# A change to a kernel

A Trainium2 kernel in Tile for eight cores. Each change is traced through the code before it is run; then its result is given, and at the end why.

## The inputs

From the reference program:

~~~python
D_MODEL = 2048
BATCH = 1
SEQ = 256
DEPTH = 1
ATTN_HEADS = 8
ATTN_HEAD_DIM = 128
MOBA_BLOCK = 256
MOBA_TOPK = 3
MOBA_Q_CHUNK = 64
REL_BUCKETS = 32
REL_MAX_DIST = 128
RET_HEADS = 8
RET_KEY_DIM = 128
RET_VAL_DIM = 256
RET_CHUNK = 128
ROPE_BASE = 10000.0
FFN_DIM = 5632
CONV_WIDTH = 3
EPS = 1e-6
ATTN_WIDTH = ATTN_HEADS * ATTN_HEAD_DIM
RET_QK_WIDTH = RET_HEADS * RET_KEY_DIM
RET_V_WIDTH = RET_HEADS * RET_VAL_DIM
IN_SPLITS = (ATTN_WIDTH, ATTN_WIDTH, ATTN_WIDTH, RET_QK_WIDTH, RET_QK_WIDTH,
             RET_V_WIDTH, RET_V_WIDTH, D_MODEL, D_MODEL)
IN_WIDTH = sum(IN_SPLITS)
N_MOD = 6
kernel_name = "hybrid_moba_retention_block"
_drawn_inputs = setup_float32
def setup_float32(seed: int = 0) -> dict:
    key = jax.random.key(0)
    ks = jax.random.split(key, 18)
    f32 = jnp.float32
    L = DEPTH
    def nrm(k, shape, scale):
        return jax.random.normal(k, shape, f32) * scale
    return {
        "x": nrm(ks[0], (BATCH, SEQ, D_MODEL), 1.0),
        "c": nrm(ks[1], (BATCH, D_MODEL), 1.0),
        "w_ada": nrm(ks[2], (L, D_MODEL, N_MOD * D_MODEL), D_MODEL ** -0.5),
        "b_ada": nrm(ks[3], (L, N_MOD * D_MODEL), 0.01),
        "norm1_g": 1.0 + nrm(ks[4], (L, D_MODEL), 0.02),
        "w_in": nrm(ks[5], (L, D_MODEL, IN_WIDTH), D_MODEL ** -0.5),
        "q_norm_g": 1.0 + nrm(ks[6], (L, ATTN_HEAD_DIM), 0.02),
        "k_norm_g": 1.0 + nrm(ks[7], (L, ATTN_HEAD_DIM), 0.02),
        "rel_bias": nrm(ks[8], (REL_BUCKETS, ATTN_HEADS), 0.3),
        "ret_norm_g": 1.0 + nrm(ks[9], (L, RET_V_WIDTH), 0.02),
        "w_attn_br": nrm(ks[10], (L, ATTN_WIDTH, D_MODEL), ATTN_WIDTH ** -0.5),
        "w_ret_br": nrm(ks[11], (L, RET_V_WIDTH, D_MODEL), RET_V_WIDTH ** -0.5),
        "w_o": nrm(ks[12], (L, D_MODEL, D_MODEL), D_MODEL ** -0.5),
        "norm2_g": 1.0 + nrm(ks[13], (L, D_MODEL), 0.02),
        "w_up": nrm(ks[14], (L, D_MODEL, 2 * FFN_DIM), D_MODEL ** -0.5),
        "conv_w": nrm(ks[15], (L, CONV_WIDTH, 2 * FFN_DIM), CONV_WIDTH ** -0.5),
        "conv_b": nrm(ks[16], (L, 2 * FFN_DIM), 0.01),
        "w_down": nrm(ks[17], (L, FFN_DIM, D_MODEL), FFN_DIM ** -0.5),
    }
def setup_float32(seed=0):
    import zlib
    import numpy as np
    out = dict(_drawn_inputs(seed))
    spreads = {}
    factors = {'b_ada': 3.424,
     'norm1_g': 5.321,
     'q_norm_g': 8.0,
     'k_norm_g': 8.0,
     'rel_bias': 10.779,
     'ret_norm_g': 8.0,
     'norm2_g': 14.28,
     'conv_b': 33.289}
    for name, (base, spread) in spreads.items():
        noise = np.random.default_rng([zlib.crc32(name.encode()), seed]).standard_normal(out[name].shape)
        drawn = base * np.exp(spread * noise) if base else spread * noise
        out[name] = __import__('jax').numpy.asarray(drawn.astype(out[name].dtype))
    for name, factor in factors.items():
        out[name] = (out[name] * factor).astype(out[name].dtype)
    return out
def setup_inputs():
    return {k: jnp.asarray(v).astype(jnp.bfloat16) for k, v in setup_float32(0).items()}
~~~

## The kernel

This version passes the check below.

~~~python
import math
import numpy as np
import ml_dtypes
import concourse.bass as bass
from concourse import mybir
BF = mybir.dt.bfloat16
F32 = mybir.dt.float32
ALU = mybir.AluOpType
ACT = mybir.ActivationFunctionType
AX = mybir.AxisListType
D = 2048
S = 256
KT = D // 128
FFN = 5632
FC = FFN // 8
EPS = 1e-6
GROUPS = [list(range(8))]
ALL8 = ("core_a", "core_b", "hbm")
def input_shard_spec():
    return {
        "x": (None, None, ALL8),
        "norm1_g": (None, ALL8),
        "norm2_g": (None, ALL8),
        "ret_norm_g": (None, ALL8),
        "rel_bias": (None, ALL8),
        "w_attn_br": (None, None, ALL8),
        "w_ret_br": (None, None, ALL8),
        "w_o": (None, None, ALL8),
        "w_down": (None, ALL8, None),
    }
def _bucket(n):
    n = np.maximum(np.asarray(n), 0)
    nf = np.maximum(n, 1).astype(np.float32)
    large = 16 + (np.log(nf / np.float32(16)) / np.float32(math.log(8.0)) * np.float32(16)).astype(np.int32)
    return np.where(n < 16, n, np.minimum(large, 31))
def _tables():
    onehot = np.zeros((33, 383), np.float32)
    for m in range(383):
        d = 255 - m
        if d >= 0:
            onehot[_bucket(d), m] = 1.0
        else:
            onehot[32, m] = 1.0
    half = 64
    freqs = np.power(np.float32(10000.0), -np.arange(half, dtype=np.float32) / half)
    ang = np.arange(S, dtype=np.float32)[None, :] * freqs[:, None]
    cos = np.concatenate([np.cos(ang), np.cos(ang)], 0)
    sin = np.concatenate([np.sin(ang), -np.sin(ang)], 0)
    rope = np.stack([cos, sin], 1)
    dec = np.zeros((8, 128, 256), np.float64)
    p = np.arange(128)[:, None]
    c = np.arange(256)[None, :]
    for h in range(8):
        g = 1.0 - 2.0 ** (-5.0 - h)
        dec[h] = np.where(c >= p, g ** np.maximum(c - p, 0), 0.0) * 128.0**-0.5
    eye = np.stack([np.eye(128), np.eye(128)[::-1]], 1)
    b = ml_dtypes.bfloat16
    return (onehot.astype(b), rope.astype(b), dec.astype(np.float32), eye.astype(b))
def kernel(tc, ins, outs):
    nc = tc.nc
    out = outs[0]
    onehot_np, rope_np, dec_np, eye_np = _tables()
    onehot_d = nc.inline_tensor(onehot_np, "onehot_tab")
    rope_d = nc.inline_tensor(rope_np, "rope_tab")
    dec_d = nc.inline_tensor(dec_np, "dec_tab")
    eye_d = nc.inline_tensor(eye_np, "eye_tab")
    ext_d = nc.dram_tensor("bias_ext", [1, 384], BF)
    V, A, T, G, SP = nc.vector, nc.scalar, nc.tensor, nc.gpsimd, nc.sync
    DI = mybir.DependencyInfo(mybir.DependencyClass.Sync, mybir.DependencyReason.DATA)
    pid = SP.partition_id()
    import contextlib
    with contextlib.ExitStack() as es:
        cst = es.enter_context(tc.sbuf_pool(name="cst", bufs=1))
        wp = es.enter_context(tc.sbuf_pool(name="wp", bufs=1))
        sb = es.enter_context(tc.sbuf_pool(name="sb", bufs=1))
        pa = es.enter_context(tc.psum_pool(name="pa", bufs=1))
        ssa = sb.tile([128, 8, 2], F32, name="ssa")
        hT8 = sb.tile([128, 8, 512], BF, name="hT8")
        eva = sb.tile([128, 8, 256], BF, name="eva")
        evr = sb.tile([128, 8, 512], BF, name="evr")
        ev3s = [sb.tile([128, 8, 256], BF, name=f"ev3_{h}") for h in range(2)]
        ev4 = sb.tile([128, 8, 2, 260], BF, name="ev4")
        cc = es.enter_context(tc.collective(
            replica_groups=GROUPS, shared_outs=[t[:] for t in (ssa, hT8, eva, evr, *ev3s, ev4)], sems=15))
        free_sems = list(cc.sems)
        es.enter_context(tc.manual_schedule())
        def psum(tag, dt=F32):
            bufs = {"acc": 5, "tr": 2, "mv": 1}[tag]
            return pa.tile([128, 2048 // (2 if dt == BF else 4)], dt, tag=tag, bufs=bufs, name=tag)
        def xchg(dst, src, **kw):
            sem = free_sems.pop(0)
            cc.remote_dma_broadcast_einops(dst, src, remote_sem=sem, **kw)
            cc.wait_inc(sem, 16, acquire=[dst])
        chain = []
        def wload1(dst, src, depth=3):
            d = SP.dma_start(out=dst, in_=src)
            if len(chain) >= depth:
                tc.add_manual_dep(d.ins, chain[-depth].ins.name, DI, reason="bounded queue")
            chain.append(d)
            return d
        def wload(dst, src, parts=2, depth=3, gate=None):
            n = dst.shape[1]
            for a in range(0, n, n // parts):
                d = wload1(dst[:, a:a + n // parts, :], src[:, a:a + n // parts, :], depth)
                if gate is not None:
                    tc.add_manual_dep(d.ins, gate.ins.name, DI, reason="exchange first")
                    gate = None
        w8 = lambda name, shape=(KT, 256): wp.tile([128, *shape], BF, tag="w8", bufs=8, name=name)
        kview = lambda ap: ap.rearrange("(k p) n -> p k n", p=128)
        win = ins["w_in"]
        wup = ins["w_up"]
        ada = {}
        def adaload(sec, **kw):
            ada[sec] = w8(f"ada{sec}")
            wload(ada[sec][:], kview(ins["w_ada"][0, :, bass.ds(pid * 256 + sec * 2048, 256)]), **kw)
        def winload(dst, col, n, **kw):
            wload(dst, kview(win[0, :, bass.ds(pid * n + col, n)]), **kw)
        rowsC = cst.tile([16, 128], BF, name="rowsC")
        rowsP = cst.tile([20, 128], BF, name="rowsP")
        rowsB = cst.tile([44, 128], BF, name="rowsB")
        xs = sb.tile([128, 2, 256], BF, name="xs")
        A.dma_start(out=xs[:], in_=ins["x"].rearrange("o (h p) n -> p (o h) n", p=128))
        eye = cst.tile([128, 2, 128], BF, name="eye")
        G.dma_start(out=eye[:], in_=eye_d[:, :, :])
        ident = eye[:, 0, :]
        anti = eye[:, 1, :]
        A.dma_start(out=rowsC[:], in_=ins["c"].rearrange("o (r p) -> (o r) p", p=128))
        mhalf = cst.tile([128, 4], F32, name="mhalf")
        V.memset(mhalf[:], -0.5)
        warm = cst.tile([128, 2], F32, name="warm")
        A.activation(warm[:], mhalf[:, 0:2], ACT.Tanh)
        for a, n, nm in ((12, 2, "norm1_g"), (14, 2, "norm2_g"), (16, 2, "ret_norm_g"), (18, 1, "q_norm_g"),
                         (19, 1, "k_norm_g")):
            A.dma_start(out=rowsP[a:a + n, :], in_=ins[nm].rearrange("o (r p) -> (o r) p", p=128))
        adaload(1)
        SP.dma_start(out=rowsP[0:12, :],
                     in_=ins["b_ada"].rearrange("o (s n) -> (o s) n", s=6)[:, bass.ds(pid * 256, 256)]
                     .rearrange("s (j p) -> s j p", p=128))
        adaload(0)
        relc = cst.tile([33, 1], BF, name="relc")
        V.memset(relc[32:33, :], -1.0e30)
        onehot = cst.tile([33, 383], BF, name="onehot")
        rope = cst.tile([128, 2, 256], BF, name="rope")
        dec = cst.tile([128, 256], F32, name="dec")
        acts = [sb.tile([128, 256], BF, name=f"act{i}") for i in range(6)]
        V.memset(acts[5][64:128, :], 0.0)
        onesb = cst.tile([128, 1], BF, name="onesb")
        V.memset(onesb[:], 1.0)
        onesf = cst.tile([128, 128], F32, name="onesf")
        V.memset(onesf[:], 1.0)
        ss0 = sb.tile([128, 2], F32, name="ss0")
        junk = sb.tile([128, 256], BF, name="junk")
        for h in range(2):
            V.scalar_tensor_tensor(junk[:], xs[:, h, :], 1.0, xs[:, h, :], ALU.mult, ALU.mult,
                                   accum_out=ss0[:, h:h + 1])
        xchg(ssa[:], ss0[:], repeat="R p f -> S p R f")
        G.dma_start(out=relc[0:32, :], in_=ins["rel_bias"][:, :])
        G.dma_start(out=onehot[:], in_=onehot_d[:, :])
        wsec = {}
        def secload(nm, col, **kw):
            wsec[nm] = w8("w" + nm)
            winload(wsec[nm][:], col, 256, **kw)
        secload("ga", 9216)
        pt = psum("tr", BF)
        T.transpose(pt[:, 0:16], rowsC[:], ident[0:16, 0:16])
        colC = cst.tile([128, 16], F32, name="colC")
        V.tensor_copy(colC[:], pt[:, 0:16])
        th = sb.tile([128, 16], F32, name="th")
        A.activation(th[:], colC[:], ACT.Tanh, scale=0.5)
        pxr = psum("tr", BF)
        for h in range(2):
            for j in range(2):
                T.transpose(pxr[:, j * 256 + h * 128:j * 256 + h * 128 + 128], xs[:, h, j * 128:(j + 1) * 128], ident)
        xT = sb.tile([128, 2, 256], BF, name="xT")
        V.tensor_copy(xT[:].rearrange("p a b -> p (a b)"), pxr[:, 0:512])
        sc = sb.tile([128, 16], F32, name="sc")
        V.scalar_tensor_tensor(sc[:], th[:], 1.0, colC[:], ALU.add, ALU.mult)
        csil = sb.tile([128, 16], BF, name="csil")
        V.tensor_scalar(csil[:], sc[:], 0.5, None, ALU.mult)
        mod = sb.tile([128, 6, 2], F32, name="mod")
        def modmm(sec):
            pm = psum("mv")
            for kk in range(0, KT, 8):
                for j in range(2):
                    for k in range(kk, kk + 8):
                        T.matmul(pm[:, j:j + 1], lhsT=ada[sec][:, k, j * 128:(j + 1) * 128], rhs=csil[:, k:k + 1],
                                 start=k == 0 and j == 0, stop=k == KT - 1 and j == 1)
            return pm
        def modadd(sec, pm):
            V.tensor_tensor(mod[:, sec, :], pm[:, 0:2], b_adac[:, sec, :], ALU.add)
        rs1 = sb.tile([128, 2], F32, name="rs1")
        V.tensor_reduce(rs1[:], ssa[:].rearrange("p r h -> p h r"), op=ALU.add, axis=AX.X)
        V.tensor_scalar(rs1[:], rs1[:], 1.0 / D, EPS, ALU.mult, ALU.add)
        rstd1 = sb.tile([128, 2], F32, name="rstd1")
        G.tensor_tensor(rstd1[:], rs1[:], mhalf[:, 0:2], ALU.pow)
        xn = sb.tile([128, 2, 256], BF, name="xn")
        for h in range(2):
            V.tensor_scalar(xn[:, h, :], xs[:, h, :], rstd1[:, h:h + 1], None, ALU.mult)
        pm1 = modmm(1)
        pt2 = psum("tr", BF)
        T.transpose(pt2[:, 0:20], rowsP[:], ident[0:20, 0:20])
        colA = cst.tile([128, 20], F32, name="colA")
        V.tensor_copy(colA[:], pt2[:, 0:20])
        b_adac = colA[:, 0:12].rearrange("p (s j) -> p s j", j=2)
        g1c, g2c, grc = colA[:, 12:14], colA[:, 14:16], colA[:, 16:18]
        modadd(1, pm1)
        A1 = sb.tile([128, 2], F32, name="A1")
        V.scalar_tensor_tensor(A1[:], mod[:, 1, :], 1.0, g1c, ALU.add, ALU.mult)
        pxn = psum("tr", BF)
        for h in range(2):
            for j in range(2):
                T.transpose(pxn[:, j * 256 + h * 128:j * 256 + h * 128 + 128], xn[:, h, j * 128:(j + 1) * 128], ident)
        pm0 = modmm(0)
        modadd(0, pm0)
        hown = sb.tile([128, 2, 256], BF, name="hown")
        for j in range(2):
            ho = V.tensor_scalar(hown[:, j, :], pxn[:, j * 256:(j + 1) * 256], A1[:, j:j + 1], mod[:, 0, j:j + 1],
                                 ALU.mult, ALU.add)
            xchg(hT8[:, :, j * 256:(j + 1) * 256], hown[:, j, :], repeat="R p f -> S p R f")
        hT = hT8[:].rearrange("p r (j t) -> p (r j) t", j=2)
        KO = list(range(0, KT, 2)) + list(range(1, KT, 2))
        pe = psum("mv")
        T.matmul(pe[0:1, 0:383], lhsT=relc[:], rhs=onehot[:], start=True, stop=True)
        extr = sb.tile([1, 384], BF, name="extr")
        V.tensor_copy(extr[:, 0:383], pe[0:1, 0:383])
        G.dma_start(out=rope[:], in_=rope_d[:, :, :])
        G.dma_start(out=ext_d[:, 0:383], in_=extr[:, 0:383])
        biasT = cst.tile([128, 256], BF, name="biasT")
        G.dma_start(out=biasT[:], in_=bass.AP(ext_d, 0, [[1, 128], [1, 256]]))
        wqk = w8("wqk")
        for i in range(2):
            winload(wqk[:, :, i * 128:(i + 1) * 128], 1024 * i, 128, gate=ho if i == 0 else None)
        wv = wp.tile([128, KT, 128], BF, name="wv")
        winload(wv[:], 2048, 128)
        cw = ins["conv_w"][0]
        for base, nt, src in ((0, 3, cw), (33, 1, ins["conv_b"])):
            for half in range(2):
                b0 = base + half * 5 * nt
                SP.dma_start(out=rowsB[b0:b0 + 5 * nt, :],
                             in_=src[:, bass.ds(pid * FC + half * FFN, 640)].rearrange("o (r p) -> o r p", p=128))
                SP.dma_start(out=rowsB[base + 10 * nt:base + 11 * nt, half * 64:half * 64 + 64],
                             in_=src[:, bass.ds(pid * FC + half * FFN + 640, 64)])
        SP.dma_start(out=dec[:], in_=dec_d[bass.ds(pid, 1), :, :].rearrange("o p c -> p (o c)"))
        wqk2 = w8("wqk2")
        for i in range(2):
            winload(wqk2[:, :, i * 128:(i + 1) * 128], 3072 + 1024 * i, 128)
        secload("vr", 5120)
        secload("gr", 7168, parts=4)
        secload("gb", 11264, parts=4)
        watt = wp.tile([128, 8, 256], BF, name="watt")
        wload(watt[:], kview(ins["w_attn_br"][0]), parts=2)
        wret = w8("wret")
        wload(wret[:], kview(ins["w_ret_br"][0]), parts=4)
        adaload(2, parts=4)
        wo = w8("wo")
        wload(wo[:], kview(ins["w_o"][0]), parts=4)
        adaload(4, parts=4)
        adaload(3, parts=4)
        up0 = []
        for half in range(2):
            t = w8(f"up0{half}")
            wload(t[:], kview(wup[0, :, bass.ds(pid * FC + half * FFN, 256)]), parts=4)
            up0.append(t)
        up1 = wp.tile([128, KT, 2, 448], BF, name="up1")
        for a in range(0, KT, 4):
            for half in range(2):
                wload1(up1[:, a:a + 4, half, :], kview(wup[0, :, bass.ds(pid * FC + half * FFN + 256, 448)])[:, a:a + 4, :])
        wd = []
        for kt in range(0, 6, 2):
            t = w8(f"wd{kt}", (2, D))
            for i in range(2):
                rows = 128 if kt + i < 5 else 64
                wload1(t[0:rows, i, :], ins["w_down"][0, (kt + i) * 128:(kt + i) * 128 + rows, :])
                wd.append(t[:, i, :])
        adaload(5)
        def proj_t(nm):
            p = psum("acc")
            for ks in (KO[:8], KO[8:]):
                for j in range(2):
                    for k in ks:
                        T.matmul(p[:, j * 256:(j + 1) * 256], lhsT=wsec[nm][:, k, j * 128:(j + 1) * 128],
                                 rhs=hT[:, k, :], start=k == 0 and j == 0, stop=k == KT - 1 and j == 1)
            return p
        def gate_tanh(nm):
            p = proj_t(nm)
            t = sb.tile([128, 2, 256], BF, name="t" + nm)
            A.activation(t[:].rearrange("p a b -> p (a b)"), p[:], ACT.Tanh, scale=0.5)
            return t
        tga = gate_tanh("ga")
        pqk = psum("acc")
        ss = sb.tile([128, 4], F32, name="ss")
        for h in range(2):
            for k in range(KT):
                T.matmul(pqk[:, h * 256:(h + 1) * 256], lhsT=hT[:, k, h * 128:(h + 1) * 128], rhs=wqk[:, k, :],
                         start=k == 0, stop=k == KT - 1)
            for qk in range(2):
                A.activation(junk[:, 0:128], pqk[:, h * 256 + qk * 128:h * 256 + qk * 128 + 128], ACT.Square,
                             accum_out=ss[:, h * 2 + qk:h * 2 + qk + 1])
        ssm = sb.tile([128, 4], F32, name="ssm")
        V.tensor_scalar(ssm[:], ss[:], 1.0 / 128, EPS, ALU.mult, ALU.add)
        rqk = sb.tile([128, 4], F32, name="rqk")
        G.tensor_tensor(rqk[:], ssm[:], mhalf[:], ALU.pow)
        qkn = sb.tile([128, 2, 2, 128], BF, name="qkn")
        for h in range(2):
            for qk in range(2):
                V.tensor_scalar(qkn[:, qk, h, :], pqk[:, h * 256 + qk * 128:h * 256 + qk * 128 + 128],
                                rqk[:, h * 2 + qk:h * 2 + qk + 1], None, ALU.mult)
        pva = psum("acc")
        for h in range(2):
            for k in range(KT):
                T.matmul(pva[:, h * 128:(h + 1) * 128], lhsT=hT[:, k, h * 128:(h + 1) * 128], rhs=wv[:, k, :],
                         start=k == 0, stop=k == KT - 1)
        vA = sb.tile([128, 2, 128], BF, name="vA")
        V.tensor_copy(vA[:].rearrange("p a b -> p (a b)"), pva[:, 0:256])
        pr = psum("acc")
        for qk in range(2):
            for k in range(KT):
                T.matmul(pr[:, qk * 256:(qk + 1) * 256], lhsT=wqk2[:, k, qk * 128:(qk + 1) * 128], rhs=hT[:, k, :],
                         start=k == 0, stop=k == KT - 1)
            if qk == 0:
                pq = psum("tr", BF)
                for i in range(2):
                    for h in range(2):
                        T.transpose(pq[:, i * 256 + h * 128:i * 256 + h * 128 + 128], qkn[:, i, h, :], ident)
        qT = sb.tile([128, 256], BF, name="qT")
        kTt = sb.tile([128, 256], BF, name="kTt")
        V.tensor_scalar(qT[:], pq[:, 0:256], colA[:, 18:19], None, ALU.mult)
        V.tensor_scalar(kTt[:], pq[:, 256:512], colA[:, 19:20], 128.0**-0.5, ALU.mult, ALU.mult)
        ps = psum("acc")
        s0, s1 = ps[:, 0:128], ps[:, 128:384]
        T.matmul(s0, lhsT=qT[:, 0:128], rhs=kTt[:, 0:128], start=True, stop=False)
        T.matmul(s0, lhsT=anti, rhs=biasT[:, 128:256], start=False, stop=True)
        T.matmul(s1, lhsT=qT[:, 128:256], rhs=kTt[:, :], start=True, stop=False)
        T.matmul(s1, lhsT=anti, rhs=biasT[:, 0:256], start=False, stop=True)
        nmx = sb.tile([128, 2], F32, name="nmx")
        sm = sb.tile([128, 2], F32, name="sm")
        pe_ = sb.tile([128, 384], F32, name="pexp")
        pn = sb.tile([128, 384], BF, name="pn")
        rsm = sb.tile([128, 2], F32, name="rsm")
        for h, (a, b) in enumerate(((0, 128), (128, 384))):
            V.tensor_reduce(nmx[:, h:h + 1], ps[:, a:b], op=ALU.max, axis=AX.X, negate=True)
            A.activation(pe_[:, a:b], ps[:, a:b], ACT.Exp, bias=nmx[:, h:h + 1], accum_out=sm[:, h:h + 1])
        qkr = sb.tile([128, 2, 256], BF, name="qkr")
        for qk in range(2):
            src = pr[:, qk * 256:(qk + 1) * 256]
            t1 = sb.tile([128, 256], F32, tag="t1", bufs=1, name="t1")
            t2 = sb.tile([128, 256], F32, tag="t2", bufs=1, name="t2")
            V.tensor_tensor(t1[:], src, rope[:, 0, :], ALU.mult)
            V.tensor_tensor(t2[0:64, :], src[64:128, :], rope[64:128, 1, :], ALU.mult)
            V.tensor_tensor(t2[64:128, :], src[0:64, :], rope[0:64, 1, :], ALU.mult)
            V.tensor_tensor(qkr[:, qk, :], t1[:], t2[:], ALU.add)
            if qk == 0:
                V.reciprocal(rsm[:], sm[:])
                for h, (a, b) in enumerate(((0, 128), (128, 384))):
                    V.tensor_scalar(pn[:, a:b], pe_[:, a:b], rsm[:, h:h + 1], None, ALU.mult)
        pv = psum("acc")
        for h in range(2):
            for k in range(KT):
                T.matmul(pv[:, h * 256:(h + 1) * 256], lhsT=hT[:, k, h * 128:(h + 1) * 128], rhs=wsec["vr"][:, k, :],
                         start=k == 0, stop=k == KT - 1)
        vR = sb.tile([128, 512], BF, name="vR")
        A.copy(vR[:], pv[:, :])
        pp = psum("tr", BF)
        for i in range(3):
            T.transpose(pp[:, i * 128:(i + 1) * 128], pn[:, i * 128:(i + 1) * 128], ident)
        pT = sb.tile([128, 384], BF, name="pT")
        V.tensor_copy(pT[:], pp[:, 0:384])
        pz = psum("acc")
        T.matmul(pz[:, 0:256], lhsT=qkr[:, 1, 0:128], rhs=qkr[:, 0, :], start=True, stop=True)
        T.matmul(pz[:, 256:384], lhsT=qkr[:, 1, 128:256], rhs=qkr[:, 0, 128:256], start=True, stop=True)
        sd = sb.tile([128, 384], BF, name="sd")
        V.tensor_tensor(sd[:, 0:256], pz[:, 0:256], dec[:], ALU.mult)
        V.tensor_tensor(sd[:, 256:384], pz[:, 256:384], dec[:, 0:128], ALU.mult)
        pg = psum("acc")
        def gr_mm(j):
            for k in range(KT):
                T.matmul(pg[:, j * 256:(j + 1) * 256], lhsT=wsec["gr"][:, k, j * 128:(j + 1) * 128], rhs=hT[:, k, :],
                         start=k == 0, stop=k == KT - 1)
        po = psum("acc")
        T.matmul(po[:, 0:128], lhsT=vA[:, 0, :], rhs=pT[:, 0:128], start=True, stop=True)
        T.matmul(po[:, 128:256], lhsT=vA[:, 0, :], rhs=pT[:, 128:256], start=True, stop=False)
        T.matmul(po[:, 128:256], lhsT=vA[:, 1, :], rhs=pT[:, 256:384], start=False, stop=True)
        mya = sb.tile([128, 256], BF, name="mya")
        A.copy(mya[:], po[:, 0:256])
        xchg(eva[:], mya[:], repeat="R p f -> S p R f")
        py = psum("acc")
        T.matmul(py[:, 0:256], lhsT=sd[:, 0:128], rhs=vR[:, 0:256], start=True, stop=True)
        T.matmul(py[:, 256:512], lhsT=sd[:, 128:256], rhs=vR[:, 0:256], start=True, stop=False)
        T.matmul(py[:, 256:512], lhsT=sd[:, 256:384], rhs=vR[:, 256:512], start=False, stop=True)
        st = sb.tile([128, 2, 6], F32, name="st")
        mv = sb.tile([128, 2, 2], F32, name="mv_")
        for h in range(2):
            V.bn_stats(st[:, h, :], py[:, h * 256:(h + 1) * 256])
            V.bn_aggr(mv[:, h, :], st[:, h, :])
        ve = sb.tile([128, 2], F32, name="ve")
        V.tensor_scalar(ve[:], mv[:, :, 1], EPS, None, ALU.add)
        rsr = sb.tile([128, 2], F32, name="rsr")
        G.tensor_tensor(rsr[:], ve[:], mhalf[:, 0:2], ALU.pow)
        gr_mm(0)
        tg = sb.tile([128, 512], BF, name="tg")
        sg = sb.tile([128, 512], BF, name="sg")
        A.activation(tg[:, 0:256], pg[:, 0:256], ACT.Tanh, scale=0.5)
        zr = sb.tile([128, 2, 256], BF, name="zr")
        for h in range(2):
            V.tensor_scalar(zr[:, h, :], py[:, h * 256:(h + 1) * 256], mv[:, h, 0:1], rsr[:, h:h + 1],
                            ALU.subtract, ALU.mult)
        V.scalar_tensor_tensor(sg[:, 0:256], tg[:, 0:256], 1.0, pg[:, 0:256], ALU.add, ALU.mult)
        gr_mm(1)
        A.activation(tg[:, 256:512], pg[:, 256:512], ACT.Tanh, scale=0.5)
        grh = sb.tile([128, 2], F32, name="grh")
        V.tensor_scalar(grh[:], grc, 0.5, None, ALU.mult)
        pzt = psum("tr", BF)
        for j in range(2):
            for h in range(2):
                T.transpose(pzt[:, j * 256 + h * 128:j * 256 + h * 128 + 128], zr[:, h, j * 128:(j + 1) * 128], ident)
        myr = sb.tile([128, 2, 256], BF, name="myr")
        V.scalar_tensor_tensor(myr[:, 0, :], pzt[:, 0:256], grh[:, 0:1], sg[:, 0:256], ALU.mult, ALU.mult)
        V.scalar_tensor_tensor(sg[:, 256:512], tg[:, 256:512], 1.0, pg[:, 256:512], ALU.add, ALU.mult)
        V.scalar_tensor_tensor(myr[:, 1, :], pzt[:, 256:512], grh[:, 1:2], sg[:, 256:512], ALU.mult, ALU.mult)
        xchg(evr[:], myr[:].rearrange("p a b -> p (a b)"), repeat="R p f -> S p R f")
        tgb = gate_tanh("gb")
        A.activation(warm[:], mhalf[:, 0:2], ACT.Silu)
        x1T = sb.tile([128, 2, 256], F32, name="x1T")
        x1b = sb.tile([128, 2, 256], BF, name="x1b")
        pba = psum("acc")
        for j in range(2):
            for r in range(8):
                T.matmul(pba[:, j * 256:(j + 1) * 256], lhsT=watt[:, r, j * 128:(j + 1) * 128], rhs=eva[:, r, :],
                         start=r == 0, stop=r == 7)
        u1 = sb.tile([128, 2, 256], F32, name="u1")
        V.scalar_tensor_tensor(u1[:], tga[:], 1.0, pba[:].rearrange("p (j t) -> p j t", j=2), ALU.add, ALU.mult)
        for h in range(2):
            hs = slice(h * 128, (h + 1) * 128)
            pb = psum("acc")
            for j in range(2):
                for k in range(KT):
                    o = 256 * (k % 2) + h * 128
                    T.matmul(pb[:, j * 128:j * 128 + 128], lhsT=wret[:, k, j * 128:(j + 1) * 128],
                             rhs=evr[:, k // 2, o:o + 128], start=k == 0, stop=k == KT - 1)
            u2 = sb.tile([128, 2, 128], F32, tag="u2", bufs=2, name="u2")
            V.scalar_tensor_tensor(u2[:], tgb[:, :, hs], 1.0, pb[:, 0:256].rearrange("p (j t) -> p j t", j=2),
                                   ALU.add, ALU.mult)
            m3 = sb.tile([128, 2, 128], BF, tag="m3", bufs=2, name="m3")
            V.tensor_tensor(m3[:], u1[:, :, hs], u2[:], ALU.add)
            xchg(ev3s[h][:], m3[:].rearrange("p a b -> p (a b)"), repeat="R p f -> S p R f")
        modadd(2, modmm(2))
        gate1h = sb.tile([128, 2], F32, name="gate1h")
        V.tensor_scalar(gate1h[:], mod[:, 2, :], 0.5, None, ALU.mult)
        ptb = psum("tr", BF)
        T.transpose(ptb[:, 0:44], rowsB[:], ident[0:44, 0:44])
        cv = cst.tile([128, 4, 11], F32, name="cv")
        wsum = cst.tile([128, 11], F32, name="wsum")
        A2 = sb.tile([128, 2], F32, name="A2")
        for h in range(2):
            hs = slice(h * 128, (h + 1) * 128)
            p = psum("acc")
            for j in range(2):
                for k in range(KT):
                    T.matmul(p[:, j * 128:j * 128 + 128], lhsT=wo[:, k, j * 128:(j + 1) * 128],
                             rhs=ev3s[h][:, k // 2, (k % 2) * 128:(k % 2) * 128 + 128], start=k == 0, stop=k == KT - 1)
            m4 = sb.tile([128, 260], BF, tag="m4", bufs=2, name="m4")
            sq = sb.tile([128, 2, 128], BF, tag="sq", bufs=2, name="sq")
            for j in range(2):
                V.scalar_tensor_tensor(x1T[:, j, hs], p[:, j * 128:j * 128 + 128], gate1h[:, j:j + 1], xT[:, j, hs],
                                       ALU.mult, ALU.add)
                A.activation(sq[:, j, :], x1T[:, j, hs], ACT.Square)
            if h == 0:
                modadd(4, modmm(4))
                V.scalar_tensor_tensor(A2[:], mod[:, 4, :], 1.0, g2c, ALU.add, ALU.mult)
            for j in range(2):
                V.tensor_scalar(m4[:, j * 129:j * 129 + 128], x1T[:, j, hs], A2[:, j:j + 1], None, ALU.mult)
            pss = psum("mv")
            for j in range(2):
                T.matmul(pss[:, 0:1], lhsT=sq[:, j, :], rhs=onesb[:], start=j == 0, stop=j == 1)
            V.tensor_copy(m4[:, 258:260].bitcast(F32), pss[:, 0:1])
            if h == 0:
                modadd(3, modmm(3))
            for j in range(2):
                V.tensor_copy(m4[:, j * 129 + 128:j * 129 + 129], mod[:, 3, j:j + 1])
            xchg(ev4[:, :, h, :].bitcast(F32), m4[:].bitcast(F32), repeat="R p f -> S p R f")
            G.tensor_copy(x1b[:, :, hs], x1T[:, :, hs])
            if h == 0:
                V.tensor_copy(cv[:, 0:3, 0:5], ptb[:, 0:15].rearrange("p (a b) -> p a b", a=3))
                V.tensor_copy(cv[:, 0:3, 5:10], ptb[:, 15:30].rearrange("p (a b) -> p a b", a=3))
                V.tensor_copy(cv[:, 0:3, 10], ptb[:, 30:33])
                V.tensor_copy(cv[:, 3, :], ptb[:, 33:44])
                V.tensor_tensor(wsum[:], cv[:, 0, :], cv[:, 1, :], ALU.add)
                V.tensor_tensor(wsum[:], wsum[:], cv[:, 2, :], ALU.add)
        wmix = wp.tile([128, KT, 128], BF, name="wmix")
        def up_w(ti, k):
            if ti == 10:
                return wmix[:, k, :]
            part, c = divmod(ti, 5)
            if c < 2:
                return up0[part][:, k, c * 128:(c + 1) * 128]
            return up1[:, k, part, (c - 2) * 128:(c - 1) * 128]
        rb = sb.tile([128, 2, 128], F32, name="rb")
        def rstd2(h):
            tot = sb.tile([128, 1], F32, tag="tot", bufs=2, name="tot")
            V.tensor_reduce(tot[:], ev4[:, :, h, 258:260].bitcast(F32).rearrange("p r o -> p (r o)"),
                            op=ALU.add, axis=AX.X)
            V.tensor_scalar(tot[:], tot[:], 1.0 / D, EPS, ALU.mult, ALU.add)
            rst = sb.tile([128, 1], F32, tag="rst", bufs=2, name="rst")
            G.tensor_tensor(rst[:], tot[:], mhalf[:, 0:1], ALU.pow)
            dg = sb.tile([128, 128], F32, tag="dg", bufs=2, name="dg")
            V.tensor_scalar(dg[:], ident, rst[:, 0:1], None, ALU.mult)
            return dg
        def rstd2b(h, dg):
            prb = psum("mv")
            T.matmul(prb[:, 0:128], lhsT=onesf[:], rhs=dg[:], start=True, stop=True)
            A.copy(rb[:, h, :], prb[:, 0:128])
        def up_mm(p, ti, hs):
            n = 129 * len(hs)
            o0 = 129 * hs[0]
            for k in range(KT):
                o = (k % 2) * 129
                T.matmul(p[:, o0:o0 + n], lhsT=up_w(ti, k), rhs=ev4[:, k // 2, hs[0]:hs[-1] + 1, o:o + 129],
                         start=k == 0, stop=k == KT - 1)
        stage = {}
        def evac(ti, p):
            pv2 = p[:, 0:258].rearrange("p (h t) -> p h t", h=2)
            u = sb.tile([128, 258], BF, tag="ub", bufs=4, name="ub")
            cbt = sb.tile([128, 1], F32, tag="cbt", bufs=4, name="cbt")
            V.tensor_scalar(u[:, 0:2], p[:, 128:129].to_broadcast([128, 2]), -1.0, None, ALU.mult)
            V.scalar_tensor_tensor(cbt[:], p[:, 128:129], wsum[:, ti:ti + 1], cv[:, 3, ti:ti + 1], ALU.mult, ALU.add)
            V.tensor_tensor(u[:, 2:258].rearrange("p (h t) -> p h t", h=2), pv2[:, :, 0:128], rb[:], ALU.mult)
            a1 = sb.tile([128, 256], F32, tag="a1", bufs=4, name="a1")
            A.activation(a1[:], u[:, 2:258], ACT.Identity, bias=cbt[:], scale=cv[:, 2, ti:ti + 1])
            stage[ti] = (u, a1)
        def tap1(ti):
            u, a1 = stage[ti]
            a2 = sb.tile([128, 256], F32, tag="a2", bufs=4, name="a2")
            V.scalar_tensor_tensor(a2[:], u[:, 1:257], cv[:, 1, ti:ti + 1], a1[:], ALU.mult, ALU.add)
            stage[ti] = (u, a2)
        def tap0(ti):
            u, a2 = stage[ti]
            a3 = sb.tile([128, 256], F32, tag="a3", bufs=4, name="a3")
            V.scalar_tensor_tensor(a3[:], u[:, 0:256], cv[:, 0, ti:ti + 1], a2[:], ALU.mult, ALU.add)
            stage[ti] = a3
            if ti >= 5:
                sgt = sb.tile([128, 256], F32, tag="sgt", bufs=2, name="sgt")
                src, dst = (a3[:], sgt[:]) if ti < 10 else (a3[64:128, :], sgt[0:64, :])
                A.activation(dst, src, ACT.Silu)
                stage["s", ti] = dst
        def prod(ti):
            if ti < 5:
                return
            if ti < 10:
                V.tensor_tensor(acts[ti - 5][:], stage[ti - 5][:], stage["s", ti], ALU.mult)
            else:
                V.tensor_tensor(acts[5][0:64, :], stage[10][0:64, :], stage["s", ti], ALU.mult)
        fifo = []
        def step(ti=None, p=None):
            fifo.append(ti)
            n = len(fifo)
            for lag, f in ((3, prod), (2, tap0), (1, tap1)):
                if n > lag and fifo[n - 1 - lag] is not None:
                    f(fifo[n - 1 - lag])
            if ti is not None:
                evac(ti, p)
        dg2 = sb.tile([128, 2, 128], BF, name="dg2")
        ev5 = [eva[:, :, 0:128], eva[:, :, 128:256], evr[:, :, 0:128], evr[:, :, 128:256]]
        def down(h, j):
            hs = slice(h * 128, (h + 1) * 128)
            P = ev3s[h][:].rearrange("p a b -> p (a b)")[:, j * 1024:(j + 1) * 1024]
            for q in range(2):
                p = psum("acc")
                for i in range(4):
                    nt = (q * 4 + i) * 2 + j
                    for kt in range(6):
                        T.matmul(p[:, i * 128:(i + 1) * 128], lhsT=wd[kt][:, nt * 128:(nt + 1) * 128],
                                 rhs=acts[kt][:, hs], start=kt == 0, stop=kt == 5)
                if q % 2:
                    A.copy(P[:, 512:1024], p[:])
                else:
                    V.tensor_copy(P[:, 0:512], p[:])
            xchg(ev5[2 * h + j], P, rearrange="R p (S f) -> S p R f")
        m6s = [sb.tile([128, 256], BF, name=f"m6_{h}") for h in range(2)]
        def total(h, j):
            hs = slice(h * 128, (h + 1) * 128)
            js = slice(j * 128, (j + 1) * 128)
            pf = psum("acc")
            T.matmul(pf[:, 0:128], lhsT=x1b[:, j, hs], rhs=ident, start=True, stop=False)
            for s in range(8):
                T.matmul(pf[:, 0:128], lhsT=ev5[2 * h + j][:, s, :], rhs=dg2[:, j, :], start=False, stop=s == 7)
            V.tensor_copy(m6s[h][:, js], pf[:, 0:128])
        def finish(h):
            hs = slice(h * 128, (h + 1) * 128)
            ev6 = hT8[:, :, h * 256:(h + 1) * 256]
            xchg(ev6, m6s[h][:], repeat="R p f -> S p R f")
            SP.dma_start(out=out[0, hs, :].rearrange("t (r n) -> t r n", r=8), in_=ev6)
        order = [0, 5, 1, 6, 2, 7, 3, 8, 4, 9, 10]
        first = [psum("acc") for _ in range(4)]
        up_mm(first[0], order[0], [0])
        dgs = rstd2(0)
        up_mm(first[1], order[1], [0])
        rstd2b(0, dgs)
        up_mm(first[2], order[2], [0])
        up_mm(first[3], order[3], [0])
        dgs = rstd2(1)
        G.tensor_copy(wmix[:].rearrange("p k (a n) -> p k a n", a=2), up1[:, :, :, 384:448])
        G.memset(wd[5][64:128, :], 0.0)
        for i, ti in enumerate(order):
            if i < 4:
                up_mm(first[i], ti, [1])
                if i == 0:
                    rstd2b(1, dgs)
                step(ti, first[i])
            else:
                p = psum("acc")
                up_mm(p, ti, [0, 1])
                step(ti, p)
        pm5 = modmm(5)
        for _ in range(3):
            step()
        modadd(5, pm5)
        for j in range(2):
            V.tensor_scalar(dg2[:, j, :], ident, mod[:, 5, j:j + 1], None, ALU.mult)
        down(0, 0)
        down(0, 1)
        down(1, 0)
        total(0, 0)
        total(0, 1)
        finish(0)
        down(1, 1)
        total(1, 0)
        total(1, 1)
        finish(1)
~~~

## The check

Each version is built for the chip and then run in the instruction-level simulator with its race detector on. The run must end, and the outputs must be finite and agree with the reference within bounds. A version can fail by a data race, a semaphore race, a deadlock, NaN or inf, wrong values, a read of memory that it has not written, or a refusal by the build. The simulator fills memory that was never written with NaN and refuses most reads of bytes that still belong to an earlier tile. Tile gives a tile its slot at its first write; tiles of one tag take their slots in the order in which the code first writes them, while other ready work may be reordered; a deadlock over slots is found when the kernel is built.

## Change 1, to the kernel above

~~~diff
--- before.py
+++ after.py
@@ -251,16 +251,17 @@
         wload(watt[:], kview(ins["w_attn_br"][0]), parts=2)
         wret = w8("wret")
         wload(wret[:], kview(ins["w_ret_br"][0]), parts=4)
-        adaload(2, parts=4)
         wo = w8("wo")
-        wload(wo[:], kview(ins["w_o"][0]), parts=4)
-        adaload(4, parts=4)
-        adaload(3, parts=4)
+        wload(wo[:], kview(ins["w_o"][0]), parts=4, depth=4)
+        adaload(2, parts=4, depth=4)
+        adaload(4, parts=4, depth=4)
         up0 = []
         for half in range(2):
             t = w8(f"up0{half}")
-            wload(t[:], kview(wup[0, :, bass.ds(pid * FC + half * FFN, 256)]), parts=4)
+            wload(t[:], kview(wup[0, :, bass.ds(pid * FC + half * FFN, 256)]), parts=4, depth=4)
             up0.append(t)
+            if half == 0:
+                adaload(3, parts=4, depth=4)
         up1 = wp.tile([128, KT, 2, 448], BF, name="up1")
         for a in range(0, KT, 4):
             for half in range(2):
@@ -371,11 +372,12 @@
         sd = sb.tile([128, 384], BF, name="sd")
         V.tensor_tensor(sd[:, 0:256], pz[:, 0:256], dec[:], ALU.mult)
         V.tensor_tensor(sd[:, 256:384], pz[:, 256:384], dec[:, 0:128], ALU.mult)
-        pg = psum("acc")
         def gr_mm(j):
+            pg = psum("acc")
             for k in range(KT):
-                T.matmul(pg[:, j * 256:(j + 1) * 256], lhsT=wsec["gr"][:, k, j * 128:(j + 1) * 128], rhs=hT[:, k, :],
+                T.matmul(pg[:, 0:256], lhsT=wsec["gr"][:, k, j * 128:(j + 1) * 128], rhs=hT[:, k, :],
                          start=k == 0, stop=k == KT - 1)
+            return pg
         po = psum("acc")
         T.matmul(po[:, 0:128], lhsT=vA[:, 0, :], rhs=pT[:, 0:128], start=True, stop=True)
         T.matmul(po[:, 128:256], lhsT=vA[:, 0, :], rhs=pT[:, 128:256], start=True, stop=False)
@@ -396,17 +398,17 @@
         V.tensor_scalar(ve[:], mv[:, :, 1], EPS, None, ALU.add)
         rsr = sb.tile([128, 2], F32, name="rsr")
         G.tensor_tensor(rsr[:], ve[:], mhalf[:, 0:2], ALU.pow)
-        gr_mm(0)
+        pg0 = gr_mm(0)
         tg = sb.tile([128, 512], BF, name="tg")
         sg = sb.tile([128, 512], BF, name="sg")
-        A.activation(tg[:, 0:256], pg[:, 0:256], ACT.Tanh, scale=0.5)
+        A.activation(tg[:, 0:256], pg0[:, 0:256], ACT.Tanh, scale=0.5)
         zr = sb.tile([128, 2, 256], BF, name="zr")
         for h in range(2):
             V.tensor_scalar(zr[:, h, :], py[:, h * 256:(h + 1) * 256], mv[:, h, 0:1], rsr[:, h:h + 1],
                             ALU.subtract, ALU.mult)
-        V.scalar_tensor_tensor(sg[:, 0:256], tg[:, 0:256], 1.0, pg[:, 0:256], ALU.add, ALU.mult)
-        gr_mm(1)
-        A.activation(tg[:, 256:512], pg[:, 256:512], ACT.Tanh, scale=0.5)
+        V.scalar_tensor_tensor(sg[:, 0:256], tg[:, 0:256], 1.0, pg0[:, 0:256], ALU.add, ALU.mult)
+        pg1 = gr_mm(1)
+        A.activation(tg[:, 256:512], pg1[:, 0:256], ACT.Tanh, scale=0.5)
         grh = sb.tile([128, 2], F32, name="grh")
         V.tensor_scalar(grh[:], grc, 0.5, None, ALU.mult)
         pzt = psum("tr", BF)
@@ -415,7 +417,7 @@
                 T.transpose(pzt[:, j * 256 + h * 128:j * 256 + h * 128 + 128], zr[:, h, j * 128:(j + 1) * 128], ident)
         myr = sb.tile([128, 2, 256], BF, name="myr")
         V.scalar_tensor_tensor(myr[:, 0, :], pzt[:, 0:256], grh[:, 0:1], sg[:, 0:256], ALU.mult, ALU.mult)
-        V.scalar_tensor_tensor(sg[:, 256:512], tg[:, 256:512], 1.0, pg[:, 256:512], ALU.add, ALU.mult)
+        V.scalar_tensor_tensor(sg[:, 256:512], tg[:, 256:512], 1.0, pg1[:, 0:256], ALU.add, ALU.mult)
         V.scalar_tensor_tensor(myr[:, 1, :], pzt[:, 256:512], grh[:, 1:2], sg[:, 256:512], ALU.mult, ALU.mult)
         xchg(evr[:], myr[:].rearrange("p a b -> p (a b)"), repeat="R p f -> S p R f")
         tgb = gate_tanh("gb")
@@ -443,49 +445,64 @@
             m3 = sb.tile([128, 2, 128], BF, tag="m3", bufs=2, name="m3")
             V.tensor_tensor(m3[:], u1[:, :, hs], u2[:], ALU.add)
             xchg(ev3s[h][:], m3[:].rearrange("p a b -> p (a b)"), repeat="R p f -> S p R f")
-        modadd(2, modmm(2))
-        gate1h = sb.tile([128, 2], F32, name="gate1h")
-        V.tensor_scalar(gate1h[:], mod[:, 2, :], 0.5, None, ALU.mult)
         ptb = psum("tr", BF)
         T.transpose(ptb[:, 0:44], rowsB[:], ident[0:44, 0:44])
         cv = cst.tile([128, 4, 11], F32, name="cv")
         wsum = cst.tile([128, 11], F32, name="wsum")
+        V.tensor_copy(cv[:, 0:3, 0:5], ptb[:, 0:15].rearrange("p (a b) -> p a b", a=3))
+        V.tensor_copy(cv[:, 0:3, 5:10], ptb[:, 15:30].rearrange("p (a b) -> p a b", a=3))
+        V.tensor_copy(cv[:, 0:3, 10], ptb[:, 30:33])
+        V.tensor_copy(cv[:, 3, :], ptb[:, 33:44])
+        V.tensor_tensor(wsum[:], cv[:, 0, :], cv[:, 1, :], ALU.add)
+        V.tensor_tensor(wsum[:], wsum[:], cv[:, 2, :], ALU.add)
+        gate1h = sb.tile([128, 2], F32, name="gate1h")
         A2 = sb.tile([128, 2], F32, name="A2")
-        for h in range(2):
-            hs = slice(h * 128, (h + 1) * 128)
+        m4s = [sb.tile([128, 260], BF, name=f"m4_{h}") for h in range(2)]
+        for j in range(2):
+            V.memset(m4s[0][:, j * 129 + 128:j * 129 + 129], 0.0)
+        def wo_mm(h):
             p = psum("acc")
             for j in range(2):
                 for k in range(KT):
                     T.matmul(p[:, j * 128:j * 128 + 128], lhsT=wo[:, k, j * 128:(j + 1) * 128],
                              rhs=ev3s[h][:, k // 2, (k % 2) * 128:(k % 2) * 128 + 128], start=k == 0, stop=k == KT - 1)
-            m4 = sb.tile([128, 260], BF, tag="m4", bufs=2, name="m4")
+            return p
+        def x1_half(h, p):
+            hs = slice(h * 128, (h + 1) * 128)
             sq = sb.tile([128, 2, 128], BF, tag="sq", bufs=2, name="sq")
             for j in range(2):
                 V.scalar_tensor_tensor(x1T[:, j, hs], p[:, j * 128:j * 128 + 128], gate1h[:, j:j + 1], xT[:, j, hs],
                                        ALU.mult, ALU.add)
                 A.activation(sq[:, j, :], x1T[:, j, hs], ACT.Square)
-            if h == 0:
-                modadd(4, modmm(4))
-                V.scalar_tensor_tensor(A2[:], mod[:, 4, :], 1.0, g2c, ALU.add, ALU.mult)
-            for j in range(2):
-                V.tensor_scalar(m4[:, j * 129:j * 129 + 128], x1T[:, j, hs], A2[:, j:j + 1], None, ALU.mult)
+            return sq
+        def ss_mm(sq):
             pss = psum("mv")
             for j in range(2):
                 T.matmul(pss[:, 0:1], lhsT=sq[:, j, :], rhs=onesb[:], start=j == 0, stop=j == 1)
-            V.tensor_copy(m4[:, 258:260].bitcast(F32), pss[:, 0:1])
-            if h == 0:
-                modadd(3, modmm(3))
+            return pss
+        def z_half(h, pss):
+            hs = slice(h * 128, (h + 1) * 128)
+            V.tensor_copy(m4s[h][:, 258:260].bitcast(F32), pss[:, 0:1])
             for j in range(2):
-                V.tensor_copy(m4[:, j * 129 + 128:j * 129 + 129], mod[:, 3, j:j + 1])
-            xchg(ev4[:, :, h, :].bitcast(F32), m4[:].bitcast(F32), repeat="R p f -> S p R f")
-            G.tensor_copy(x1b[:, :, hs], x1T[:, :, hs])
-            if h == 0:
-                V.tensor_copy(cv[:, 0:3, 0:5], ptb[:, 0:15].rearrange("p (a b) -> p a b", a=3))
-                V.tensor_copy(cv[:, 0:3, 5:10], ptb[:, 15:30].rearrange("p (a b) -> p a b", a=3))
-                V.tensor_copy(cv[:, 0:3, 10], ptb[:, 30:33])
-                V.tensor_copy(cv[:, 3, :], ptb[:, 33:44])
-                V.tensor_tensor(wsum[:], cv[:, 0, :], cv[:, 1, :], ALU.add)
-                V.tensor_tensor(wsum[:], wsum[:], cv[:, 2, :], ALU.add)
+                V.tensor_scalar(m4s[h][:, j * 129:j * 129 + 128], x1T[:, j, hs], A2[:, j:j + 1], None, ALU.mult)
+        def send4(h):
+            xchg(ev4[:, :, h, :].bitcast(F32), m4s[h][:].bitcast(F32), repeat="R p f -> S p R f")
+        po0 = wo_mm(0)
+        pm2 = modmm(2)
+        modadd(2, pm2)
+        V.tensor_scalar(gate1h[:], mod[:, 2, :], 0.5, None, ALU.mult)
+        sq0 = x1_half(0, po0)
+        po1 = wo_mm(1)
+        pss0 = ss_mm(sq0)
+        sq1 = x1_half(1, po1)
+        pm4 = modmm(4)
+        modadd(4, pm4)
+        V.scalar_tensor_tensor(A2[:], mod[:, 4, :], 1.0, g2c, ALU.add, ALU.mult)
+        z_half(0, pss0)
+        send4(0)
+        pss1 = ss_mm(sq1)
+        z_half(1, pss1)
+        G.tensor_copy(x1b[:], x1T[:])
         wmix = wp.tile([128, KT, 128], BF, name="wmix")
         def up_w(ti, k):
             if ti == 10:
@@ -521,8 +538,8 @@
             pv2 = p[:, 0:258].rearrange("p (h t) -> p h t", h=2)
             u = sb.tile([128, 258], BF, tag="ub", bufs=4, name="ub")
             cbt = sb.tile([128, 1], F32, tag="cbt", bufs=4, name="cbt")
-            V.tensor_scalar(u[:, 0:2], p[:, 128:129].to_broadcast([128, 2]), -1.0, None, ALU.mult)
-            V.scalar_tensor_tensor(cbt[:], p[:, 128:129], wsum[:, ti:ti + 1], cv[:, 3, ti:ti + 1], ALU.mult, ALU.add)
+            V.tensor_scalar(u[:, 0:2], p[:, 257:258].to_broadcast([128, 2]), -1.0, None, ALU.mult)
+            V.scalar_tensor_tensor(cbt[:], p[:, 257:258], wsum[:, ti:ti + 1], cv[:, 3, ti:ti + 1], ALU.mult, ALU.add)
             V.tensor_tensor(u[:, 2:258].rearrange("p (h t) -> p h t", h=2), pv2[:, :, 0:128], rb[:], ALU.mult)
             a1 = sb.tile([128, 256], F32, tag="a1", bufs=4, name="a1")
             A.activation(a1[:], u[:, 2:258], ACT.Identity, bias=cbt[:], scale=cv[:, 2, ti:ti + 1])
@@ -563,17 +580,16 @@
         def down(h, j):
             hs = slice(h * 128, (h + 1) * 128)
             P = ev3s[h][:].rearrange("p a b -> p (a b)")[:, j * 1024:(j + 1) * 1024]
-            for q in range(2):
-                p = psum("acc")
-                for i in range(4):
-                    nt = (q * 4 + i) * 2 + j
-                    for kt in range(6):
-                        T.matmul(p[:, i * 128:(i + 1) * 128], lhsT=wd[kt][:, nt * 128:(nt + 1) * 128],
-                                 rhs=acts[kt][:, hs], start=kt == 0, stop=kt == 5)
-                if q % 2:
-                    A.copy(P[:, 512:1024], p[:])
-                else:
-                    V.tensor_copy(P[:, 0:512], p[:])
+            ps = [psum("acc") for _ in range(2)]
+            for kts in (range(0, 4), range(4, 6)):
+                for q in range(2):
+                    for i in range(4):
+                        nt = (q * 4 + i) * 2 + j
+                        for kt in kts:
+                            T.matmul(ps[q][:, i * 128:(i + 1) * 128], lhsT=wd[kt][:, nt * 128:(nt + 1) * 128],
+                                     rhs=acts[kt][:, hs], start=kt == 0 and i == 0, stop=kt == 5 and i == 3)
+            V.tensor_copy(P[:, 0:512], ps[0][:])
+            A.copy(P[:, 512:1024], ps[1][:])
             xchg(ev5[2 * h + j], P, rearrange="R p (S f) -> S p R f")
         m6s = [sb.tile([128, 256], BF, name=f"m6_{h}") for h in range(2)]
         def total(h, j):
@@ -589,12 +605,17 @@
             ev6 = hT8[:, :, h * 256:(h + 1) * 256]
             xchg(ev6, m6s[h][:], repeat="R p f -> S p R f")
             SP.dma_start(out=out[0, hs, :].rearrange("t (r n) -> t r n", r=8), in_=ev6)
-        order = [0, 5, 1, 6, 2, 7, 3, 8, 4, 9, 10]
+        order = [0, 1, 5, 6, 2, 7, 3, 8, 4, 9, 10]
         first = [psum("acc") for _ in range(4)]
         up_mm(first[0], order[0], [0])
         dgs = rstd2(0)
         up_mm(first[1], order[1], [0])
         rstd2b(0, dgs)
+        pm3 = modmm(3)
+        modadd(3, pm3)
+        for j in range(2):
+            V.tensor_copy(m4s[1][:, j * 129 + 128:j * 129 + 129], mod[:, 3, j:j + 1])
+        send4(1)
         up_mm(first[2], order[2], [0])
         up_mm(first[3], order[3], [0])
         dgs = rstd2(1)
~~~

### Trace

1. The hunks in order.
 - Loads: `wo` moves ahead of `ada2`, `ada3` goes between `up00` and `up01`, and some loads get depth=4. Tag `w8` (8 slots) and the SP chain.
 - `pg` becomes two "acc" tiles, `pg0` and `pg1`, each using columns 0:256.
 - The `cv`/`wsum` copies out of `ptb` move up.
 - The `wo` loop is split into `wo_mm`, `x1_half`, `ss_mm`, `z_half` and `send4`. `m4` becomes `m4s[0..1]`. The order of the "mv" tiles `pm2`, `pss0`, `pm4`, `pss1` changes.
 - `evac` reads column 257 instead of 128.
 - `down` holds two "acc" tiles, with kt split into 0-3 and 4-5 and new start flags.
 - `order` changes, and `pm3`, its copies and `send4(1)` move after `rstd2b(0, dgs)`.

2. `w8` slots, by first write: ada1, ada0, wga, wqk, wqk2, wvr, wgr, wgb fill eight. Then come wret (after ada1), wo (ada0), ada2 (wga), ada4 (wqk), up00 (wqk2), ada3 (wvr), up01 (wgr), wd0 (wgb), wd2 (wret), wd4 (wo), ada5 (ada2). Does any SP load wait for a reader that itself needs a later load? wd4 waits for `wo_mm(1)`, which needs wo and `ev3s[1]`, both ahead of it. ada5 waits for `modmm(2)`, whose weights are the 11th load. `modmm(3)` reads the 14th. No load waits on its own successor.

3. Depth 4: `chain[-depth]` with depth 4 makes a load wait on the fourth load before it rather than the third. This only bounds the loads in flight, and every edge points backwards. The data dependency of each reader is still tracked by tile. Closed.

4. `pg0`/`pg1`: `gr_mm(0)` writes one bank's columns 0:256 with start at k==0; Tanh and `scalar_tensor_tensor` read `pg0[:, 0:256]`. `gr_mm(1)` writes a separate tile. Live "acc" tiles there are at most py, pg0, pg1 with po and pz draining, and gate_tanh("gb") follows. The readers of po (`A.copy(mya...)`) and pz (`sd`) stand earlier in the code, so five slots suffice.

5. `ptb`: the transpose writes 44 columns of a "tr" tile and the copies now follow it directly, reading columns 0:44. `cv` and `wsum` are complete before `evac`. The release of this slot is earlier than before.

6. The "mv" tag: `bufs = {"acc": 5, "tr": 2, "mv": 1}[tag]`, so one bank serves every mv tile, and a new one gets it only after all accessors of the previous one. Trace the new order.
 - `pm2 = modmm(2)` takes the slot; `modadd(2, pm2)` reads it. Freed.
 - `pss0 = ss_mm(sq0)` takes the slot on TensorE. Its only reader is `V.tensor_copy(m4s[h][:, 258:260].bitcast(F32), pss[:, 0:1])` in `z_half(0, pss0)`.
 - `sq1 = x1_half(1, po1)` does not touch pss0.
 - `pm4 = modmm(4)` first-writes the next mv tile, so its first matmul needs the slot of pss0.
 - `modadd(4, pm4)` on VectorE reads pm4, then A2, and only then does `z_half(0, pss0)` read pss0.

7. Can the pss0 read go ahead of `modadd(4, pm4)`? The copy itself needs only pss0 and writes columns 258:260 of m4s[0], so by data alone it could. But the kernel enters `es.enter_context(tc.manual_schedule())` before any of this, which by its name keeps the written order on each engine, and the Trainium skill's PSUM page says VectorE's queue is strict FIFO. With that order VectorE stands at `modadd(4, pm4)`, waiting for pm4's matmuls. Those matmuls wait for the release of pss0, and that release waits for the copy behind `modadd(4, pm4)` on VectorE. The cycle is TensorE pm4 → slot of pss0 → VectorE copy → VectorE modadd → pm4.

8. Is this ring present before the change? There each mv tile is read before the next is written: `modadd(4, modmm(4))` stands whole before `pss = psum("mv")`, whose copy stands before `modmm(3)`. Each half runs its pair to the end. The interleaving is new: pss0 is held across pm4. No other slot of tag "mv" exists to take pm4.

9. The other mv uses in the new order: `pss1` follows the read of pss0 and is read by `z_half(1, pss1)`. `rstd2b(0, dgs)` reads its prb by `A.copy` before `pm3`, and `modadd(3, pm3)` reads pm3 before `rstd2b(1, dgs)`. Those would be orderly.

10. m4s: columns 128 and 257 of `m4s[0]` are zeroed by memset; those of `m4s[1]` are filled from mod[:, 3] before `send4(1)`. Columns 0:128, 129:257 and 258:260 come from `z_half`. The shift product therefore lands in output column 129 + 128 = 257, which `evac` now reads, after `up_mm(first[i], ti, [1])` or the joint call. No unwritten byte is read.

11. `down`: start only at kt == 0 and i == 0. For q=0, i=0, kt=0 the flag clears the bank's bits; i=1, kt=0 without the flag finds them clear and overwrites, as the Trainium skill's PSUM page states; kt=1 to 3 add; the second pass, kt=4 and 5, adds. The last trip, i=3, kt=5, stops. Two tiles sit in two banks. This gives the right sums.

12. Weighing: the only fault found is the mv ring of steps 6 and 7, and it depends on no timing, since the written order of one engine and a single slot force it. It would be met when the kernel is built, before any value is computed. The remaining doubt is whether the scheduling mode lets the pss0 copy overtake `modadd(4, pm4)`. The forecast is a deadlock over the mv slot.

Verdict before the run: it deadlocks (chance of passing: 6 in 100).

### Result

The version deadlocked.

~~~text
concourse.bass_interp.DeadlockException: Deadlock detected!
Tile mv_963 (needed by I-964, InstMatmult from kernel.py::186) is waiting for a slot of tag 'mv' (without tag= or offset=, a tile's tag is its name) of pool 'pa' (bufs=1); all of that tag's slots are held by mv_955.
If the tiles on a line above must be live at the same time, raise bufs= for their tag or give some of them another tag.
Core 0, ins I-965, InstMatmult from kernel.py::186 deadlocked waiting for instruction I-964, InstMatmult from kernel.py::186 to start in instruction I-965
Core 0, ins I-966, InstMatmult from kernel.py::186 deadlocked waiting for instruction I-965, InstMatmult from kernel.py::186 to start in instruction I-966
Core 0, ins I-973, InstMatmult from kernel.py::186 deadlocked waiting for instruction I-971, InstMatmult from kernels/tile_own_a
~~~

## Trying a fix

Steps 6 and 7 found it: I-964 is the first matmul of `pm4`, whose tile mv_963 waits for mv_955, that is `pss0`, with bufs=1. A repair must read `pss0` before `modadd(4, pm4)`; copying inside `ss_mm` does so and keeps the new TensorE order.

~~~diff
--- before.py
+++ after.py
@@ -476,12 +476,11 @@
                 A.activation(sq[:, j, :], x1T[:, j, hs], ACT.Square)
             return sq
-        def ss_mm(sq):
+        def ss_mm(h, sq):
             pss = psum("mv")
             for j in range(2):
                 T.matmul(pss[:, 0:1], lhsT=sq[:, j, :], rhs=onesb[:], start=j == 0, stop=j == 1)
-            return pss
-        def z_half(h, pss):
+            V.tensor_copy(m4s[h][:, 258:260].bitcast(F32), pss[:, 0:1])
+        def z_half(h):
             hs = slice(h * 128, (h + 1) * 128)
-            V.tensor_copy(m4s[h][:, 258:260].bitcast(F32), pss[:, 0:1])
             for j in range(2):
                 V.tensor_scalar(m4s[h][:, j * 129:j * 129 + 128], x1T[:, j, hs], A2[:, j:j + 1], None, ALU.mult)
@@ -494,13 +493,13 @@
         sq0 = x1_half(0, po0)
         po1 = wo_mm(1)
-        pss0 = ss_mm(sq0)
+        ss_mm(0, sq0)
         sq1 = x1_half(1, po1)
         pm4 = modmm(4)
         modadd(4, pm4)
         V.scalar_tensor_tensor(A2[:], mod[:, 4, :], 1.0, g2c, ALU.add, ALU.mult)
-        z_half(0, pss0)
+        z_half(0)
         send4(0)
-        pss1 = ss_mm(sq1)
-        z_half(1, pss1)
+        ss_mm(1, sq1)
+        z_half(1)
         G.tensor_copy(x1b[:], x1T[:])
         wmix = wp.tile([128, KT, 128], BF, name="wmix")
~~~

The copy now stands on VectorE before `x1_half(1, po1)`, so the mv slot is released without `pm4`. VectorE then waits there for `wo_mm(1)` and the `pss0` matmuls, none of which needs a later VectorE instruction. Every other mv tile is already read before the next one is written. No tile or exchange is added, and the 15 semaphores still match 15 exchanges. The remaining risk is a fault in another hunk that the deadlock hid. Chance of passing: 88 in 100.

The patched version passed the check.

The run confirms that the build no longer deadlocks and that the values hold in the simulator; the version was not run on a chip. It cures the fault. Its price is an order that change 1 did not ask for: VectorE reaches `x1_half(1, po1)` only after the `pss0` matmuls. The sentence before the diff that a repair must read `pss0` before `modadd(4, pm4)` is too strict. By the written order, moving `pss0 = ss_mm(sq0)` just before `z_half(0, pss0)` would also break the ring, though no run here tries it. The message prints no Python names, so tying mv_955 to `pss0` rests on the written order.

## Why change 1 failed

The rule that decides is that a tile keeps its slot until its accessors are done. It comes from the message together with the Tile rules and the written order. In the original kernel `modadd(4, modmm(4))` was complete before `pss = psum("mv")`, and each `pss` was copied before the next mv tile was written, so one slot was enough.

On a chip. The build stops while the instructions are being ordered, so no program exists and nothing reaches a chip.

The trace in hindsight. Steps 6 and 7 decided it, and they hold. Step 7 inferred from the name `manual_schedule` that written order is kept on each engine; the deadlock fits that, which settles step 12's doubt about overtaking for this build. Step 2's pairing of freed `w8` slots with later loads, such as wd4 with wo, is a guess about which free slot is taken; no run shows it. In the written order `modmm(2)` stands before `wo_mm(1)`, so ada2 has its last reader before wo does. Steps 3 to 5, 10 and 11 found no fault, and the patched version keeps the lines they treat, save the copy into columns 258:260 that step 10 places in `z_half`, which moves into `ss_mm`. No run tested those hunks alone.

To carry over. When a change splits a helper so that a PSUM tile's reader moves later, list every later first write of the same tag before that reader. For each such write that finds all `bufs` slots taken, check that no accessor whose end would free its slot waits, on its own engine or through others, for that write. With `bufs=1` and the written order kept on each engine, as here, a reader behind a consumer of the next tile on its own engine is enough for a ring.
